# FFN1 ramp moved to token-stationary products, with the SwiGLU transposes postponed through a small work queue

A Trainium2 kernel in Tile, reviewed for correctness before it was run.

## The reference

~~~python
import jax, jax.numpy as jnp
from jax import lax
import numpy as np
D_MODEL = 2048
BATCH = 1
SEQ = 256
DEPTH = 1
CHUNK = 64
D_MIX = D_MODEL
D_MLSTM = D_MIX // 2
MLSTM_HEADS = 4
MLSTM_HEAD_DIM = D_MLSTM // MLSTM_HEADS
D_RGLRU = D_MIX - D_MLSTM
RG_BLOCKS = 8
RG_BLOCK_DIM = D_RGLRU // RG_BLOCKS
CONV_WIDTH = 4
RG_C = 8.0
D_FF = 5632
FFN_WEIGHT = 0.5
ALPHA = float((2 * DEPTH) ** 0.25)
BETA = float((8 * DEPTH) ** -0.25)
LN_EPS = 1e-5
N_SUBLAYERS = 3
IN_COLS = 4 * D_MLSTM + 2 * MLSTM_HEADS + 2 * D_RGLRU
kernel_name = "hybrid_mlstm_rglru_macaron_block"
def _layer_norm(x, gain=None, bias=None):
    xf = x.astype(jnp.float32)
    mu = xf.mean(-1, keepdims=True)
    var = jnp.square(xf - mu).mean(-1, keepdims=True)
    y = (xf - mu) * lax.rsqrt(var + LN_EPS)
    if gain is not None:
        y = y * gain.astype(jnp.float32) + bias.astype(jnp.float32)
    return y.astype(x.dtype)
def _swiglu(u, w13, w2):
    g, v = jnp.split(u @ w13, 2, axis=-1)
    return (jax.nn.silu(g) * v) @ w2
def _mlstm(q, k, v, i_pre, f_pre):
    B, S, H, Dh = q.shape
    nc = S // CHUNK
    def to_chunks(t):
        t = t.astype(jnp.float32).reshape((B, nc, CHUNK, H) + t.shape[3:])
        return jnp.moveaxis(jnp.moveaxis(t, 1, 0), 3, 2)
    qc = to_chunks(q)
    kc = to_chunks(k) * (Dh ** -0.5)
    vc = to_chunks(v)
    li = to_chunks(i_pre)
    lf = to_chunks(jax.nn.log_sigmoid(f_pre.astype(jnp.float32)))
    tri = jnp.tril(jnp.ones((CHUNK, CHUNK), dtype=bool))
    def step(carry, xs):
        C, n, m = carry
        qb, kb, vb, lib, lfb = xs
        b = jnp.cumsum(lfb, axis=-1)
        d = b[..., :, None] - b[..., None, :] + lib[..., None, :]
        d = jnp.where(tri, d, -jnp.inf)
        inter = b + m[..., None]
        m_t = jnp.maximum(inter, d.max(-1))
        w_intra = jnp.exp(d - m_t[..., None])
        w_inter = jnp.exp(inter - m_t)
        s = jnp.einsum('bhtd,bhsd->bhts', qb, kb) * w_intra
        num = (w_inter[..., None] * jnp.einsum('bhtd,bhde->bhte', qb, C)
               + jnp.einsum('bhts,bhse->bhte', s, vb))
        den = w_inter * jnp.einsum('bhtd,bhd->bht', qb, n) + s.sum(-1)
        h = num / jnp.maximum(jnp.abs(den), jnp.exp(-m_t))[..., None]
        b_last = b[..., -1]
        w_log = b_last[..., None] - b + lib
        m_new = jnp.maximum(b_last + m, w_log.max(-1))
        decay = jnp.exp(b_last + m - m_new)
        w_s = jnp.exp(w_log - m_new[..., None])
        C = decay[..., None, None] * C + jnp.einsum('bhs,bhsd,bhse->bhde', w_s, kb, vb)
        n = decay[..., None] * n + jnp.einsum('bhs,bhsd->bhd', w_s, kb)
        return (C, n, m_new), h
    init = (jnp.zeros((B, H, Dh, Dh), jnp.float32),
            jnp.zeros((B, H, Dh), jnp.float32),
            jnp.zeros((B, H), jnp.float32))
    _, hs = lax.scan(step, init, (qc, kc, vc, li, lf))
    hs = jnp.transpose(hs, (1, 0, 3, 2, 4)).reshape(B, S, H, Dh)
    return hs.astype(v.dtype)
def _causal_depthwise_conv(x, w, b):
    S = x.shape[1]
    xp = jnp.pad(x, ((0, 0), (CONV_WIDTH - 1, 0), (0, 0)))
    y = b
    for tap in range(CONV_WIDTH):
        y = y + xp[:, tap:tap + S] * w[tap]
    return y
def _rg_lru(x, wa, ba, wx, bx, lam):
    B, S, C = x.shape
    xb = x.reshape(B, S, RG_BLOCKS, RG_BLOCK_DIM)
    r = jax.nn.sigmoid(jnp.einsum('bsnd,nde->bsne', xb, wa).reshape(B, S, C) + ba)
    i = jax.nn.sigmoid(jnp.einsum('bsnd,nde->bsne', xb, wx).reshape(B, S, C) + bx)
    log_a = -RG_C * r.astype(jnp.float32) * jax.nn.softplus(-lam.astype(jnp.float32))
    a = jnp.exp(log_a)
    u = jnp.sqrt(-jnp.expm1(2.0 * log_a)) * (i * x).astype(jnp.float32)
    def combine(left, right):
        a1, b1 = left
        a2, b2 = right
        return a1 * a2, a2 * b1 + b2
    _, h = lax.associative_scan(combine, (a, u), axis=1)
    return h.astype(x.dtype)
def setup_inputs(seed: int = 0) -> dict:
    key = jax.random.key(seed)
    ks = jax.random.split(key, 24)
    nrm = jax.random.normal
    f32 = jnp.float32
    x = nrm(ks[0], (BATCH, SEQ, D_MODEL), f32)
    c = nrm(ks[1], (BATCH, D_MODEL), f32)
    w_ada = nrm(ks[2], (DEPTH, D_MODEL, N_SUBLAYERS * 3 * D_MODEL), f32) * D_MODEL ** -0.5
    b_ada = 0.01 * nrm(ks[3], (DEPTH, N_SUBLAYERS * 3 * D_MODEL), f32)
    ffn1_w13 = nrm(ks[4], (DEPTH, D_MODEL, 2 * D_FF), f32) * D_MODEL ** -0.5
    ffn1_w2 = nrm(ks[5], (DEPTH, D_FF, D_MODEL), f32) * (D_FF ** -0.5 * BETA)
    w_in = nrm(ks[6], (DEPTH, D_MODEL, IN_COLS), f32) * D_MODEL ** -0.5
    f_start = 4 * D_MLSTM + MLSTM_HEADS
    b_in = 0.01 * nrm(ks[7], (DEPTH, IN_COLS), f32)
    b_in = b_in.at[:, f_start:f_start + MLSTM_HEADS].add(
        jnp.linspace(3.0, 6.0, MLSTM_HEADS, dtype=f32))
    mlstm_norm_g = 1.0 + 0.02 * nrm(ks[8], (DEPTH, MLSTM_HEADS, MLSTM_HEAD_DIM), f32)
    rg_conv_w = nrm(ks[9], (DEPTH, CONV_WIDTH, D_RGLRU), f32) * CONV_WIDTH ** -0.5
    rg_conv_b = 0.01 * nrm(ks[10], (DEPTH, D_RGLRU), f32)
    rg_wa = nrm(ks[11], (DEPTH, RG_BLOCKS, RG_BLOCK_DIM, RG_BLOCK_DIM), f32) * RG_BLOCK_DIM ** -0.5
    rg_ba = 0.01 * nrm(ks[12], (DEPTH, D_RGLRU), f32)
    rg_wx = nrm(ks[13], (DEPTH, RG_BLOCKS, RG_BLOCK_DIM, RG_BLOCK_DIM), f32) * RG_BLOCK_DIM ** -0.5
    rg_bx = 0.01 * nrm(ks[14], (DEPTH, D_RGLRU), f32)
    a_pow = jax.random.uniform(ks[15], (DEPTH, D_RGLRU), f32, 0.9, 0.999)
    p = a_pow ** (1.0 / RG_C)
    rg_lambda = jnp.log(p) - jnp.log1p(-p)
    w_out = nrm(ks[16], (DEPTH, D_MIX, D_MODEL), f32) * (D_MIX ** -0.5 * BETA)
    ffn2_w13 = nrm(ks[17], (DEPTH, D_MODEL, 2 * D_FF), f32) * D_MODEL ** -0.5
    ffn2_w2 = nrm(ks[18], (DEPTH, D_FF, D_MODEL), f32) * (D_FF ** -0.5 * BETA)
    ln_g = 1.0 + 0.02 * nrm(ks[19], (DEPTH, N_SUBLAYERS, D_MODEL), f32)
    ln_b = 0.01 * nrm(ks[20], (DEPTH, N_SUBLAYERS, D_MODEL), f32)
    return {"x": x, "c": c, "w_ada": w_ada, "b_ada": b_ada,
            "ffn1_w13": ffn1_w13, "ffn1_w2": ffn1_w2,
            "w_in": w_in, "b_in": b_in, "mlstm_norm_g": mlstm_norm_g,
            "rg_conv_w": rg_conv_w, "rg_conv_b": rg_conv_b,
            "rg_wa": rg_wa, "rg_ba": rg_ba, "rg_wx": rg_wx, "rg_bx": rg_bx,
            "rg_lambda": rg_lambda, "w_out": w_out,
            "ffn2_w13": ffn2_w13, "ffn2_w2": ffn2_w2,
            "ln_g": ln_g, "ln_b": ln_b}
def reference(x, c, w_ada, b_ada, ffn1_w13, ffn1_w2, w_in, b_in, mlstm_norm_g,
              rg_conv_w, rg_conv_b, rg_wa, rg_ba, rg_wx, rg_bx, rg_lambda, w_out,
              ffn2_w13, ffn2_w2, ln_g, ln_b):
    B, S, _ = x.shape
    H, Dh = MLSTM_HEADS, MLSTM_HEAD_DIM
    for l in range(DEPTH):
        mod = (jax.nn.silu(c) @ w_ada[l] + b_ada[l]).reshape(B, N_SUBLAYERS, 3, D_MODEL)
        shift, scale, gate = mod[:, :, 0], mod[:, :, 1], mod[:, :, 2]
        def modulate(h, s):
            return _layer_norm(h) * (1.0 + scale[:, s, None, :]) + shift[:, s, None, :]
        y = _swiglu(modulate(x, 0), ffn1_w13[l], ffn1_w2[l])
        x = _layer_norm(ALPHA * x + FFN_WEIGHT * gate[:, 0, None, :] * y, ln_g[l, 0], ln_b[l, 0])
        u = modulate(x, 1)
        proj = u @ w_in[l] + b_in[l]
        q, k, v, o, i_pre, f_pre, x_rg, g_rg = jnp.split(
            proj, [D_MLSTM, 2 * D_MLSTM, 3 * D_MLSTM, 4 * D_MLSTM,
                   4 * D_MLSTM + H, 4 * D_MLSTM + 2 * H,
                   4 * D_MLSTM + 2 * H + D_RGLRU], axis=-1)
        h_m = _mlstm(q.reshape(B, S, H, Dh), k.reshape(B, S, H, Dh),
                     v.reshape(B, S, H, Dh), i_pre, f_pre)
        h_m = (_layer_norm(h_m) * mlstm_norm_g[l]).reshape(B, S, D_MLSTM) * jax.nn.sigmoid(o)
        x_rg = _causal_depthwise_conv(x_rg, rg_conv_w[l], rg_conv_b[l])
        h_r = _rg_lru(x_rg, rg_wa[l], rg_ba[l], rg_wx[l], rg_bx[l], rg_lambda[l])
        h_r = h_r * jax.nn.gelu(g_rg)
        y = jnp.concatenate([h_m, h_r], axis=-1) @ w_out[l]
        x = _layer_norm(ALPHA * x + gate[:, 1, None, :] * y, ln_g[l, 1], ln_b[l, 1])
        y = _swiglu(modulate(x, 2), ffn2_w13[l], ffn2_w2[l])
        x = _layer_norm(ALPHA * x + FFN_WEIGHT * gate[:, 2, None, :] * y, ln_g[l, 2], ln_b[l, 2])
    return x
_drawn_inputs = setup_inputs
def setup_inputs(seed=0):
    import zlib
    import numpy as np
    out = dict(_drawn_inputs(seed))
    spreads = {}
    factors = {'b_ada': 4.294,
     'mlstm_norm_g': 8.0,
     'rg_conv_b': 8.0,
     'rg_ba': 8.0,
     'rg_bx': 8.0,
     'ln_b': 2.912}
    for name, (base, spread) in spreads.items():
        noise = np.random.default_rng([zlib.crc32(name.encode()), seed]).standard_normal(out[name].shape)
        drawn = base * np.exp(spread * noise) if base else spread * noise
        out[name] = __import__('jax').numpy.asarray(drawn.astype(out[name].dtype))
    for name, factor in factors.items():
        out[name] = (out[name] * factor).astype(out[name].dtype)
    return out
~~~

## The kernel before

This version passed the check below.

Parts that the change does not touch are left out, as marked.

~~~python
from contextlib import ExitStack, contextmanager
from itertools import chain
import numpy as np
import concourse.bass as bass
import concourse.tile as tile
from concourse import mybir
from concourse._compat import with_exitstack
from concourse.masks import make_identity
F32 = mybir.dt.float32
F32R = mybir.dt.float32r
AF = mybir.ActivationFunctionType
ALU = mybir.AluOpType
P = 128
D = 2048
S = 256
KT = D // P
NT = S // P
DFF = 5632
NFF = DFF // P
H = 4
DH = 256
CW = 4
RG_C = 8.0
ALPHA = float(2.0 ** 0.25)
EPS = 1e-5
GRP = 8
STAGES = (2, 2, 4, 4, 4)
RAMP = 24
EARLY = (0, 1, 2)
RAMP_RATE = (0.67, 1.34, 0.67, 0.67, 0.9)
FFN1_RATE = 0.85
MIX_RATE = 0.55
FFN2_RATE = 0.3
MOD_ACT = (3, 2)
SLOT = 2176
AFF = 1536
NORM_DVE = 1024
@with_exitstack
def block_kernel(ctx: ExitStack, tc: tile.TileContext, a: dict, out: bass.AP):
    nc = tc.nc
    cst = ctx.enter_context(tc.tile_pool(name="cst", bufs=1))
    big = ctx.enter_context(tc.tile_pool(name="big", bufs=1))
    wp = ctx.enter_context(tc.tile_pool(name="wp", bufs=1))
    psp = ctx.enter_context(tc.tile_pool(name="psp", bufs=8, space=bass.MemoryType.PSUM))
    sm = ctx.enter_context(tc.tile_pool(name="sm", bufs=4))
    ph = ctx.enter_context(tc.tile_pool(name="ph", bufs=1))
    def slot(name, dtype=F32):
        return ph.tile([P, SLOT], dtype, tag="slot", bufs=6, name=name)
    def spare():
        return [slot(w, F32R)[:, 0:2048] for w in ("sh", "sl")]
    def bank(name):
        return psp.tile([P, 512], F32, tag="ps", name=name)
    def raw_tile(name):
        return wp.tile([P, 2048], F32, tag="raw", bufs=4, name=name)
    credit = [0.0, 0.0]
    fine = [False]
    def load(src, name, into=None):
        tick()
        raw = raw_tile("r" + name)
        nc.sync.dma_start(raw, src)
        return raw, name, into
    def split(tile, act, low):
        raw, name, into = tile
        hi, lo = into() if into else [wp.tile([P, 2048], F32R, tag=w, bufs=3, name=w[0] + name) for w in ("hi", "lo")]
        step = 512 if fine[0] else 2048
        cols = [slice(c, c + step) for c in range(0, 2048, step)]
        for w in cols:
            act.copy(cut(hi, w), like(raw[:, w], hi))
        for w in cols:
            low.tensor_sub(cut(lo, w), like(raw[:, w], lo), cut(hi, w).bitcast(F32))
        return hi, lo
    def load_w(src, name, into=None):
        return split(load(src, name, into), nc.scalar, nc.vector)
    def cut(t, w):
        return t[:, w] if len(t.shape) == 2 else t[:, w.start // P:w.stop // P, :]
    def like(ap, t):
        return ap if len(t.shape) == 2 else ap.rearrange("p (a b) -> p a b", b=P)
    class Pinned:
        def __init__(self, engine):
            self.engine = engine
            self.last = None
        def __getattr__(self, op):
            def issue(*args, **kw):
                self.last = getattr(self.engine, op)(*args, **kw)
                tc.keep_in_program_order(self.last)
                return self.last
            return issue
    V, A, G, T = (Pinned(e) for e in (nc.vector, nc.scalar, nc.gpsimd, nc.tensor))
    @contextmanager
    def behind():
        with ExitStack() as stack:
            for e in (V, A, G):
                stack.enter_context(tc.issue_after(e.last.ins))
            yield
    ident = cst.tile([P, P], F32, name="ident")
    make_identity(nc, ident)
    mhalf = cst.tile([P, 1], F32, name="mhalf")
    nc.gpsimd.memset(mhalf, -0.5)
    def rows_of(ps, col):
        for k in range(4):
            nc.tensor.matmul(ps[:, k * P:(k + 1) * P], col[:, k:k + 1].to_broadcast([P, P]), ident,
                             start=True, stop=True)
    scb = big.tile([P, D], F32, name="scb")
    sc = cst.tile([P, KT], F32, name="sc")
    nc.scalar.dma_start(sc, a["c"])
    nc.scalar.activation(sc, sc, AF.Silu)
    for n in range(4):
        ps = bank(f"pc{n}")
        rows_of(ps, sc[:, 4 * n:4 * n + 4])
        nc.scalar.copy(scb[:, n * 512:(n + 1) * 512], ps)
    x = big.tile([P, NT, D], F32, name="x")
    u2 = big.tile([P, KT, 2, S], F32R, name="u2")
    uh, ul = u2[:, :, 0, :], u2[:, :, 1, :]
    badac = cst.tile([P, 3, 3, KT], F32, name="badac")
    adac = cst.tile([P, 3, 3, KT], F32, name="adac")
    modc = adac[:, :, 0:2, :]
    gate = big.tile([P, D], F32, name="gate")
# ... lines 118 to 127 left out
    def tick():
        credit[0] += credit[1]
        while todo and credit[0] >= 1.0:
            credit[0] -= 1.0
            ada_tile()
    def gate_rows(s, weight):
        for n in range(4):
            ps = bank(f"adag{s}{n}")
            rows_of(ps, adac[:, s, 2, 4 * n:4 * n + 4])
            nc.scalar.mul(gate[:, n * 512:(n + 1) * 512], ps, weight)
    def rstd_of(var, name):
        v = sm.tile([P, 1], F32, tag="ve", name="ve" + name)
        nc.gpsimd.tensor_scalar_add(v, var, EPS)
        r = sm.tile([P, 1], F32, tag="rs", name="rs" + name)
        nc.gpsimd.tensor_tensor(r, v, mhalf, op=ALU.pow)
        return r
    def stats_of(src, name):
        st = sm.tile([P, 4, 6], F32, tag="st", name="st" + name)
        for n in range(4):
            nc.vector.bn_stats(st[:, n, :], src[:, n * 512:(n + 1) * 512])
        return st
    def aggr(st, name):
        mv = sm.tile([P, 2], F32, tag="mv", name="mv" + name)
        nc.vector.bn_aggr(mv, st.rearrange("p a b -> p (a b)"))
        return mv, rstd_of(mv[:, 1:2], name)
    def moments(st, nm):
        mv, r = aggr(st, nm)
        b = sm.tile([P, 1], F32, tag="nb", name="nb" + nm)
        nc.scalar.mul(b, mv[:, 0:1], -1.0)
        nc.scalar.activation(b, b, AF.Copy, scale=r)
        return mv, r, b
    def normed(st, t, n, nm, on_vector=0):
        mv, r, b = moments(st, nm)
        for k in range(0, D, 512):
            c = slice(k, k + 512)
            if k < on_vector:
                nc.vector.tensor_scalar(n[:, c], x[:, t, c], mv[:, 0:1], r, op0=ALU.subtract, op1=ALU.mult)
            else:
                nc.scalar.activation(n[:, c], x[:, t, c], AF.Identity, bias=b, scale=r)
    def modulate(s, ns, k0, k):
        for kt in range(k0, k0 + k, 2):
            w = min(2, k0 + k - kt)
            ps = bank(f"tu{s}_{kt}")
            for j in range(w):
                for t in range(NT):
                    nc.tensor.transpose(ps[:, j * S + t * P:j * S + (t + 1) * P],
                                        ns[t][:, (kt + j) * P:(kt + j + 1) * P], ident)
            u = sm.tile([P, 2, S], F32, tag="u", bufs=2, name=f"u{s}_{kt}")
            for j in range(w):
                nc.scalar.activation(u[:, j, :], ps[:, j * S:(j + 1) * S], AF.Identity,
                                     bias=modc[:, s, 0, kt + j:kt + j + 1],
                                     scale=modc[:, s, 1, kt + j:kt + j + 1])
            nc.scalar.copy(uh[:, kt:kt + w, :], u[:, 0:w, :])
            nc.vector.tensor_sub(ul[:, kt:kt + w, :], u[:, 0:w, :], uh[:, kt:kt + w, :].bitcast(F32))
    def ln_rows(s):
        gb = []
        for w in ("ln_g", "ln_b"):
            r = raw_tile(f"{w}{s}")
            nc.sync.dma_start(r, a[w][s:s + 1, :].to_broadcast([P, D]))
            gb.append(r)
        return gb
    def stat_w(ps, hl, w0=0, k0=0, k=KT, first=True, last=True):
        hi, lo = hl
        for j in range(k):
            w = slice(w0 + j * P, w0 + (j + 1) * P)
            st = first and j == 0
            sp = last and j == k - 1
            nc.tensor.matmul(ps, hi[:, w], uh[:, k0 + j, :], start=st, stop=False)
            nc.tensor.matmul(ps, hi[:, w], ul[:, k0 + j, :], start=False, stop=False)
            nc.tensor.matmul(ps, lo[:, w], uh[:, k0 + j, :], start=False, stop=sp)
    def stat_u(ps, hl):
        hi, lo = hl
        for k in range(KT):
            w = slice(k * P, (k + 1) * P)
            nc.tensor.matmul(ps, hi[:, w], u2[:, k].rearrange("p w b -> p (w b)"), start=k == 0, stop=False)
            nc.tensor.matmul(ps[:, 0:S], lo[:, w], uh[:, k, :], start=False, stop=k == KT - 1)
    def mov_t(ps, hl, acth, actl, k0, t, first, last):
        hi, lo = hl
        tk = slice(t * P, (t + 1) * P)
        for j in range(4):
            w = slice(j * 512, (j + 1) * 512)
            o = like(ps, hi)
            nc.tensor.matmul(o, acth[:, k0 + j, tk], cut(hi, w), start=first and j == 0, stop=False)
            nc.tensor.matmul(o, acth[:, k0 + j, tk], cut(lo, w), start=False, stop=False)
            nc.tensor.matmul(o, actl[:, k0 + j, tk], cut(hi, w), start=False, stop=last and j == 3)
    def mov_w(pss, hl, acth, actl, k0, first, last):
        for t in range(NT):
            mov_t(pss[t], hl, acth, actl, k0, t, first, last)
    def half(t):
        return lambda: [u[:, :, t * P:(t + 1) * P] for u in (uh, ul)]
    def rows(k):
        return lambda: [u2[:, i:i + 4].rearrange("p a w b -> p (a w b)") for i in (k, k + 4)]
    def residual(s, t, n, y, sts):
        c = slice(n * 512, (n + 1) * 512)
        g = sm.tile([P, 512], F32, tag="gy", bufs=2, name=f"gy{s}{t}{n}")
        nc.vector.tensor_mul(g, y, gate[:, c])
        (nc.gpsimd if sts else nc.vector).tensor_add(x[:, t, c], x[:, t, c], g)
        if sts:
            nc.vector.bn_stats(sts[t][:, n, :], x[:, t, c])
    def scale_x():
        for t in range(NT):
            A.mul(x[:, t, :], x[:, t, :], ALPHA)
    def rstd_in_order(var, nm, sign=1.0):
        v = sm.tile([P, 1], F32, tag="ve", name="ve" + nm)
        G.tensor_scalar(v, var, sign, EPS, op0=ALU.mult, op1=ALU.add)
        r = sm.tile([P, 1], F32, tag="rs", name="rs" + nm)
        G.tensor_tensor(r, v, mhalf, op=ALU.pow)
        return r
    def boundary(s, ps, hls, order, mm, sts, following):
        cs = [slice(c, c + 512) for c in range(0, D, 512)]
        ready = ()
        if following:
            tiles, nm, ready, in_slots = following
            fw = {k: load(tiles[k], f"{nm}{k}", spare if k in in_slots else None) for k in ready}
        g, b = ln_rows(s)
        if following:
            late = [k for k in range(4) if k not in ready]
            fw.update((k, load(tiles[k], f"{nm}{k}")) for k in late)
            sbt = sm.tile([P, 2], F32, tag="sb", bufs=1, name=f"sb{s}")
            sb, sbs = sbt[:, 0:1], sbt[:, 1:2]
        def products(t):
            for n in order[t]:
                if (t, n) not in ps:
                    ps[t, n] = bank(f"tl{s}{t}{n}")
                mm(ps[t, n], t, n)
        def take(t, n):
            gy = sm.tile([P, 512], F32, tag="gy", bufs=2, name=f"gy{s}{t}{n}")
            V.tensor_mul(gy, ps[t, n], gate[:, cs[n]])
            yield
            V.tensor_add(x[:, t, cs[n]], x[:, t, cs[n]], gy)
# ... lines 258 to 260 left out
        def norm(t):
            mv = sm.tile([P, 2], F32, tag="mv", name=f"mvp{s}{t}")
            V.bn_aggr(mv, sts[t].rearrange("p a b -> p (a b)"))
            r = rstd_in_order(mv[:, 1:2], f"p{s}{t}")
            sq = sm.tile([P, 2, 4], F32, tag="sq", bufs=2, name=f"sq{s}{t}")
# ... lines 266 to 268 left out
            for n, c in enumerate(cs):
                if following:
                    V.scalar_tensor_tensor(x[:, t, c], x[:, t, c], r, b[:, c], op0=ALU.mult, op1=ALU.add,
                                           accum_out=sq[:, 0, n:n + 1])
                    junk = sm.tile([P, 512], F32, tag="u", bufs=2, name=f"junk{s}{t}{n}")
# ... lines 274 to 279 left out
            if following:
                tot = sm.tile([P, 4], F32, tag="tot", bufs=2, name=f"tot{s}{t}")
# ... lines 282 to 286 left out
                nm_ = sm.tile([P, 2], F32, tag="nb", name=f"nbn{s}{t}")
# ... lines 288 to 297 left out
        def turned(t, n, k):
            pt = bank(f"tu{s}{t}_{k}")
            for j in range(4):
                T.transpose(pt[:, j * P:(j + 1) * P], n[:, (4 * k + j) * P:(4 * k + j + 1) * P], ident)
            return pt
        def u_of(t, pt, k, u=None):
            whole = u is not None
            if not whole:
                u = sm.tile([P, 4, P], F32, tag="u", bufs=2, name=f"u{s}{t}_{k}")
# ... lines 307 to 311 left out
        def split_u(t, u, k):
            tk = slice(t * P, (t + 1) * P)
            A.copy(uh[:, 4 * k:4 * k + 4, tk], u)
            V.tensor_sub(ul[:, 4 * k:4 * k + 4, tk], u, uh[:, 4 * k:4 * k + 4, tk].bitcast(F32))
        def whole_t(ps, raw, u, last):
            for j in range(4):
                nc.tensor.matmul(ps, u[:, j, :], raw[:, cs[j]], start=False, stop=last and j == 3)
# ... lines 319 to 339 left out
        many = len(order[1]) > 1
        one = norm(0)
        other = chain(takes(1, order[1]), norm(1))
        run(one, 8)
        run(other, many)
        run(one)
        run(other, many)
        n0 = slot(f"n{s}0")[:, 0:D]
        n1 = slot(f"n{s}1")[:, 0:D]
        ps0, ps1 = bank(f"{nm}0"), bank(f"{nm}1")
        pss += [ps0, ps1]
        un = {k: n0[:, cs[k - 2]].rearrange("p (a b) -> p a b", b=P) for k in late}
        n_of(0, n0, 0)
# ... lines 353 to 355 left out
        pt[1] = turned(0, n0, 1)
        def first(k):
            if k in late:
                whole_t(ps0, fw[k][0], un[k], k == 3)
            else:
                mov_t(ps0, fw[k], uh, ul, k * 4, 0, k == 0, k == 3)
        for k in range(4):
            run(other, 4)
            u_of(0, pt[k], k, un.get(k))
            if k < 2:
                n_of(0, n0, k + 2)
            if k:
                first(k - 1)
            if k < 2:
                pt[k + 2] = turned(0, n0, k + 2)
# ... lines 371 to 373 left out
        pt[0] = turned(1, n1, 0)
        first(3)
        pt[1] = turned(1, n1, 1)
        rest = list(late)
        for k in range(4):
# ... lines 379 to 381 left out
            if rest:
                fw[rest[0]] = split(fw[rest[0]], A, V)
                rest.pop(0)
            if k:
                mov_t(ps1, fw[k - 1], uh, ul, (k - 1) * 4, 1, k == 1, False)
            if k < 2:
                pt[k + 2] = turned(1, n1, k + 2)
        for k in late:
            split_u(0, un[k], k)
        mov_t(ps1, fw[3], uh, ul, 12, 1, False, True)
        fine[0] = False
        nxt.append(pss)
    def new_stats(s):
        return [sm.tile([P, 4, 6], F32, tag="sts", bufs=2, name=f"sts{s}{t}") for t in range(NT)]
    def ffn(s, w13, w2, start, following=None):
        yacc = [slot(f"yacc{t}")[:, 0:D] for t in range(NT)]
        groups = [list(range(g, min(g + GRP, NFF))) for g in range(0, NFF, GRP)]
        hts = {}
        evac = []
        b0 = RAMP // 4 if start else 0
        sts = new_stats(s)
        def new_h(gi):
            hts[gi] = [slot(f"{w}{gi}", F32R)[:, 0:GRP * S].rearrange("p (a b) -> p a b", a=GRP) for w in ("hth", "htl")]
        def rows_block(b, pg=None):
            i = 8 * (b - b0)
            if pg is None:
                pg = [bank(f"fg{s}{b}{t}") for t in range(NT)]
                for k in range(4):
                    mov_w(pg, load_w(w13[i + k], f"fg{s}_{b}{k}"), uh, ul, k * 4, k == 0, k == 3)
            pv = [bank(f"fv{s}{b}{t}") for t in range(NT)]
            for k in range(4):
                mov_w(pv, load_w(w13[i + 4 + k], f"fv{s}_{b}{k}"), uh, ul, k * 4, k == 0, k == 3)
            if 4 * b // GRP not in hts:
                new_h(4 * b // GRP)
            hth, htl = hts[4 * b // GRP]
            i = 4 * b % GRP
            for t in range(NT):
                tk = slice(t * P, (t + 1) * P)
                sg = sm.tile([P, 512], F32, tag="u", bufs=2, name=f"sg{s}{b}{t}")
                nc.scalar.activation(sg, pg[t], AF.Silu)
                nc.vector.tensor_mul(sg, sg, pv[t])
                ps = bank(f"th{b}{t}")
                for j in range(4):
                    nc.tensor.transpose(ps[:, j * P:(j + 1) * P], sg[:, j * P:(j + 1) * P], ident)
                ps = ps.rearrange("p (a b) -> p a b", a=4)
                nc.scalar.copy(hth[:, i:i + 4, tk], ps)
                nc.vector.tensor_sub(htl[:, i:i + 4, tk], ps, hth[:, i:i + 4, tk].bitcast(F32))
        def swiglu(j, g, v, nm):
            sg = sm.tile([P, 512], F32, tag="u", bufs=2, name="sg" + nm)
            nc.scalar.activation(sg, g, AF.Silu)
            nc.vector.tensor_mul(sg, sg, v)
            hth, htl = hts[j // GRP]
            i = j % GRP
            dh = hth[:, i:i + 2, :].rearrange("p a b -> p (a b)")
            nc.scalar.copy(dh, sg)
            nc.vector.tensor_sub(htl[:, i:i + 2, :].rearrange("p a b -> p (a b)"), sg, dh.bitcast(F32))
        quads = RAMP // 2
        room = [r[:, 1024 * i:1024 * (i + 1)] for r in (*yacc, gate) for i in range(2)] + [None] * 2
        room += [x[:, i // 2, 1024 * (i % 2):1024 * (i % 2 + 1)] for i in range(quads - 8)]
        part = [r is not None and (r[:, 0:512], r[:, 512:1024]) for r in room]
        def ramp(ns):
            kept = {}
            n_w = k0 = 0
            ns, rest = ns()
            for st, k in enumerate(STAGES):
                credit[:] = 0.0, RAMP_RATE[st]
                first, last = st == 0, st == len(STAGES) - 1
                if last:
                    new_h(0)
                    new_h(1)
                per = 4 // k
                held = {}
                hls = {}
                def tile_of(q):
                    nonlocal n_w
                    if q // per not in hls:
                        hls[q // per] = load_w(a["w13_r"][n_w], f"ra{n_w}")
                        n_w += 1
                    return hls[q // per]
                def banks(q):
                    if q in (6, 7):
                        if first:
                            kept[q] = (bank(f"kg{q}"), bank(f"kv{q}"))
                        return kept[q]
                    return bank(f"rg{st}_{q}"), bank(f"rv{st}_{q}")
                def products(q, pss, j0, nj, one):
                    hl = tile_of(q)
                    for i in range(4):
                        a0, a1 = j0 == 0, j0 + nj == k
                        if q in kept:
                            a0, a1 = a0 and first, a1 and last
                        if one or q in kept:
                            a0, a1 = a0 and i % 2 == 0, a1 and i % 2 == 1
                        stat_w(pss[i // 2][:, (i % 2) * S:(i % 2 + 1) * S], hl,
                               (((q % per) * 4 + i) * k + j0) * P, k0 + j0, nj, a0, a1)
                if first:
                    ada_until(0, 1, 0)
                    fine[0] = True
                    tile_of(0)
                    fine[0] = False
                    modulate(0, ns, 0, 1)
                    for q in EARLY:
                        held[q] = banks(q)
                        products(q, held[q], 0, 1, True)
                        if q == EARLY[0]:
                            rest()
                    ada_until(0, 1, 1)
                    modulate(0, ns, 1, 1)
                for q in range(quads):
                    if q == quads - per and not last:
                        k1 = k0 + k
                        ada_until(0, 1, k1 + STAGES[st + 1] - 1)
                        modulate(0, ns, k1, STAGES[st + 1])
                    if q in held:
                        pss = held[q]
                        products(q, pss, 1, k - 1, True)
                    else:
                        tile_of(q)
                        pss = banks(q)
                        products(q, pss, 0, k, False)
                    if q not in kept:
                        for ps, p in zip(pss, part[q]):
                            if first:
                                nc.scalar.copy(p, ps)
                            else:
                                nc.vector.tensor_add(p, p, ps)
                    if last and q < 8:
                        swiglu(2 * q, *(kept.get(q) or part[q]), f"r{q}")
                k0 += k
        def g1(gi):
            grp = groups[gi]
            if start and gi == 2:
                new_h(gi)
                for q in range(8, quads):
                    swiglu(2 * q, *part[q], f"r{q}")
                with tc.issue_after(evac[-1].ins):
                    nc.scalar.dma_start(bq, a["b_s"])
                    nc.scalar.dma_start(rgp, a["rgp"])
                for t in range(NT):
                    nc.scalar.dma_start(x[:, t, :], a["x"][t * P:(t + 1) * P, :])
                scale_x()
                return
            for b in range(grp[0] // 4, grp[-1] // 4 + 1):
                if b or start:
                    rows_block(b)
        def g2(gi):
            grp = groups[gi]
            hth, htl = hts[gi]
            nk = len(grp) // 4
            for n in range(4):
                c = slice(n * 512, (n + 1) * 512)
                pss = [bank(f"py{gi}_{n}_{t}") for t in range(NT)]
                for k in range(nk):
                    kg = grp[0] // 4 + k
                    mov_w(pss, load_w(w2[kg * 4 + n], f"w2{s}_{kg}_{n}"), hth, htl, k * 4,
                          k == 0, k == nk - 1)
                for t in range(NT):
                    if gi == 0:
                        evac.append(nc.scalar.copy(yacc[t][:, c], pss[t]))
                    else:
                        nc.vector.tensor_add(yacc[t][:, c], yacc[t][:, c], pss[t])
        ps_last = {}
        def g2_kept(gi):
            hth, htl = hts[gi]
            for t in range(NT):
                for n in range(4):
                    ps_last[t, n] = bank(f"tl{s}{t}{n}")
            for n in range(4):
                for k in range(2):
                    hl = load_w(w2[(2 * gi + k) * 4 + n], f"w2{s}_{2 * gi + k}_{n}")
                    for t in range(NT):
                        mov_t(ps_last[t, n], hl, hth, htl, k * 4, t, k == 0, False)
        done = 0
        if start is not None:
            ramp(start)
            credit[:] = 0.0, FFN1_RATE
            done = 2
            g2(0)
        else:
            pg = nxt.pop()
            credit[:] = -2.0, FFN2_RATE
            rows_block(0, pg)
        for gi in range(done, len(groups)):
            g1(gi)
            if gi == 2 and not start:
                scale_x()
            if gi == len(groups) - 2:
                ada_until(s, 2, KT - 1)
                gate_rows(s, 0.5)
            if gi == len(groups) - 1:
                g2_kept(gi - 1)
            elif gi:
                g2(gi - 1)
                if gi == len(groups) - 2:
                    credit[:] = 0.0, 0.0
                    for t in range(NT):
                        for n in range(4):
                            residual(s, t, n, yacc[t][:, n * 512:(n + 1) * 512], None)
        if following:
            ada_until(s + 1, 1, KT - 1)
        hth, htl = hts[len(groups) - 1]
        credit[:] = 0.0, 0.0
        fine[0] = True
        hls = [load_w(w2[(NFF // 4 - 1) * 4 + n], f"w2{s}l{n}", (spare, half(0), half(1), None)[n]) for n in range(4)]
        boundary(s, ps_last, hls, ((0, 1, 2, 3), (3, 0, 1, 2)),
                 lambda ps, t, n: mov_t(ps, hls[n], hth, htl, 0, t, False, True), sts, following)
    def log1p_exp_neg(dst, src, z, q):
        nc.vector.scalar_tensor_tensor(z, src, -1.0, src, op0=ALU.mult, op1=ALU.max)
# ... lines 590 to 599 left out
    bq = cst.tile([P, 33], F32, name="bq")
    rgp = cst.tile([P, 8, 8], F32, name="rgp")
    spt = cst.tile([P, 5, 8], F32, name="spt")
# ... lines 603 to 610 left out
    def mixer(following):
# ... lines 612 to 614 left out
        def causal():
            nc.gpsimd.memset(msk, 0.0)
            nc.gpsimd.affine_select(out=msk, in_=msk, compare_op=ALU.is_ge, fill=-1e30, base=0,
                                    pattern=[[1, S]], channel_multiplier=-1)
        def proj(i0, n, dst, after=None):
            for i in range(n):
                ps = bank(f"pj{i0 + i}")
                stat_u(ps, load_w(a["w_s"][i0 + i], f"s{i0 + i}"))
                nc.scalar.activation(dst[:, i, -S:], ps[:, 0:S], AF.Identity, bias=bq[:, i0 + i:i0 + i + 1])
                nc.vector.tensor_add(dst[:, i, -S:], dst[:, i, -S:], ps[:, S:])
                if after and i in after:
                    after[i]()
        def brow(src, c, name):
            r = sm.tile([P, 512], F32, tag="gy", bufs=2, name=name)
            nc.scalar.dma_start(r, src[:, c].to_broadcast([P, 512]))
            return r
        for n in range(2):
            c = slice(n * 512, (n + 1) * 512)
            w = [a["w_vo"][8 + n * 4 + k] for k in range(4)]
            if n == 0:
                pss = nxt.pop()
                credit[:] = -2.0, MIX_RATE
                og = slot("og")[:, 0:2048].rearrange("p (t d) -> p t d", t=NT)
            else:
                pss = [bank(f"po{n}{t}") for t in range(NT)]
                for k in range(4):
                    mov_w(pss, load_w(w[k], f"o{n}{k}"), uh, ul, k * 4, k == 0, k == 3)
            with behind():
                bias = brow(a["b_vo"], slice(1024 + n * 512, 1024 + (n + 1) * 512), f"bo{n}")
                gain = brow(a["mng"], c, f"gn{n}")
                for t in range(NT):
# ... lines 646 to 659 left out
        gcol = sm.tile([P, 64], F32, tag="gcol", bufs=1, name="gcol")[:, 0:8]
        emc = sm.tile([P, 8], F32, tag="emc", bufs=1, name="emc")
# ... lines 662 to 698 left out
        def recurrence():
            for n in range(0, 8, 2):
# ... lines 701 to 705 left out
                sq = sm.tile([P, 2, S], F32, tag="u", bufs=2, name=f"sq{n}")
# ... lines 707 to 713 left out
        def rg_out():
            for n in range(0, 8, 2):
                b = slice(n, n + 2)
                t2 = sm.tile([P, 2, S], F32, tag="u", bufs=2, name=f"t2{n}")
# ... lines 718 to 765 left out
        def head_out(h, dw):
            for t in range(NT):
# ... lines 768 to 772 left out
                rd = sm.tile([P, 1], F32, tag="rd", name="rd" + nm)
# ... lines 774 to 777 left out
                st = sm.tile([P, 6], F32, tag="hst", name="hst" + nm)
                nc.vector.bn_stats(st, pn[:, 0:DH])
                mv = sm.tile([P, 2], F32, tag="hmv", name="hmv" + nm)
                nc.vector.bn_aggr(mv, st)
                ve = sm.tile([P, 1], F32, tag="hve", name="hve" + nm)
# ... lines 783 to 799 left out
        pss = {}
        def out_tile(n, k, first, last):
            if first:
                pss[n] = [bank(f"pw{n}{t}") for t in range(NT)]
            ah, al = (uh, ul) if k < 2 else (rh, rl)
            mov_w(pss[n], load_w(a["w_out"][k * 4 + n], f"wo{n}{k}"), ah, al, k % 2 * 4, first, last)
            if last:
                for t in range(NT):
                    residual(s, t, n, pss[n][t], sts)
        dws = {}
        for h in range(H):
            qt_ = sm.tile([P, 2, S], F32, tag="u", bufs=2, name=f"qt{h}")
# ... lines 812 to 816 left out
            qts = qt_
        out_tile(0, 2, True, False)
        head_out(H - 2, dws[H - 2])
        dws[H - 1] = head(H - 1, qts)
        out_tile(0, 3, False, False)
        head_out(H - 1, dws[H - 1])
        out_tile(1, 2, True, False)
        for h in range(H):
            head_split(h)
        out_tile(1, 3, False, False)
        for n in range(2):
            out_tile(n, 0, False, False)
            out_tile(n, 1, False, True)
        for i, k in enumerate((2, 3, 0, 1)):
            out_tile(2, k, i == 0, i == 3)
        ada_until(2, 1, KT - 1)
        credit[:] = 0.0, 0.0
        fine[0] = True
        order = ((2, 3, 0, 1), (2, 0, 3, 1))
        hls = {k: load_w(a["w_out"][k * 4 + 3], f"wo3{k}", {1: rows(8), 3: spare}.get(k)) for k in order[0]}
        def last(ps, t, n):
            for i, k in enumerate(order[t]):
                ah, al = (uh, ul) if k < 2 else (rh, rl)
                mov_t(ps, hls[k], ah, al, k % 2 * 4, t, i == 0, i == 3)
        boundary(s, {}, hls, ((3,), (3,)), last, sts, following)
    def start():
        for t in range(NT):
# ... lines 844 to 849 left out
        def norm(c):
            for t in range(NT):
                mv, r, b = mom[t]
                nc.scalar.activation(n0[t][:, c], x[:, t, c], AF.Identity, bias=b, scale=r)
        norm(slice(0, STAGES[0] * P))
        return n0, lambda: norm(slice(STAGES[0] * P, D))
    nxt = []
    ffn(0, a["w13_1"], a["w2_1"], start, (a["w_vo"][8:12], "o0", (0, 2, 1), (2,)))
    softplus_lambda()
    mixer((a["w13_2"][0:4], "fg", (0, 1), (1,)))
    ffn(2, a["w13_2"], a["w2_2"], None)
def _ada_tiles():
    out = [(0, j, kt) for kt in range(KT) for j in range(2)] + [(0, 2, kt) for kt in range(KT)]
    out += [(1, j, kt) for kt in range(KT) for j in range(2)] + [(1, 2, kt) for kt in range(KT)]
    out += [(2, j, kt) for kt in range(KT) for j in range(2)] + [(2, 2, kt) for kt in range(KT)]
    return out
def _cols(w):
    k, n = w.shape
    return np.ascontiguousarray(w.reshape(k // P, P, n // P, P).transpose(2, 1, 0, 3)).reshape(n // P, P, k)
def _rows(w):
    k, n = w.shape
    return np.ascontiguousarray(w.reshape(k // 512, 4, P, n // 512, 512).transpose(0, 3, 2, 1, 4)).reshape(
        k // 512, n // 512, P, 2048)
def _chan(v):
    return np.ascontiguousarray(v.reshape(-1, P).T)
def _layout(x, c, w_ada, b_ada, ffn1_w13, ffn1_w2, w_in, b_in, mlstm_norm_g, rg_conv_w, rg_conv_b, rg_wa, rg_ba,
            rg_wx, rg_bx, rg_lambda, w_out, ffn2_w13, ffn2_w2, ln_g, ln_b):
    o = {}
    o["x"] = np.ascontiguousarray(x[0])
    o["c"] = _chan(c[0])
    w = w_ada[0].reshape(D, 3, 3, KT, P).transpose(1, 2, 3, 4, 0)
    o["w_ada"] = np.stack([w[t] for t in _ada_tiles()])
    o["b_ada"] = _chan(b_ada[0])
    for i, (w13, w2) in enumerate(((ffn1_w13, ffn1_w2), (ffn2_w13, ffn2_w2)), 1):
        o[f"w13_{i}"] = np.concatenate([
            _rows(np.ascontiguousarray(w13[0][:, c + v:c + v + 512])).reshape(-1, P, 2048)
            for c in range(RAMP * P if i == 1 else 0, DFF, 512) for v in (0, DFF)])
        o[f"w2_{i}"] = _rows(w2[0]).reshape(-1, P, 2048)
    w = ffn1_w13[0].reshape(KT, P, 2, NFF, P)[:, :, :, :RAMP].reshape(KT, P, 2, RAMP // 2, 2, P)
    k0, tiles = 0, []
    for k in STAGES:
        t = w[k0:k0 + k].transpose(3, 1, 2, 4, 0, 5).reshape(RAMP * k // 8, 4 // k, P, 4 * k * P)
        tiles.append(t.transpose(0, 2, 1, 3).reshape(-1, P, 2048))
        k0 += k
    o["w13_r"] = np.concatenate(tiles)
    w, b = w_in[0], b_in[0]
    wif = np.zeros((D, P), w.dtype)
    bif = np.zeros((P,), b.dtype)
    for j in range(2):
        wif[:, 32 * j:32 * j + 4] = w[:, 4096 + 4 * j:4100 + 4 * j]
        bif[32 * j:32 * j + 4] = b[4096 + 4 * j:4100 + 4 * j]
    order = [slice(4104, 5128), slice(5128, 6152), slice(1024, 2048), slice(0, 1024)]
    o["w_s"] = np.concatenate([_cols(wif)] + [_cols(np.ascontiguousarray(w[:, r])) for r in order])
    o["b_s"] = _chan(np.concatenate([bif] + [b[r] for r in order]))
    o["w_vo"] = np.concatenate([
        _rows(np.ascontiguousarray(w[:, r])).transpose(1, 0, 2, 3).reshape(8, P, 2048)
        for r in (slice(2048, 3072), slice(3072, 4096))])
    o["b_vo"] = np.ascontiguousarray(b[2048:4096].reshape(1, 2048))
    o["mng"] = np.ascontiguousarray(mlstm_norm_g[0].reshape(1, 1024))
    o["rgp"] = np.ascontiguousarray(np.stack(
        [_chan(rg_conv_w[0, t]) for t in range(CW)] +
        [_chan(r[0]) for r in (rg_conv_b, rg_ba, rg_bx, rg_lambda)], 1))
    o["wax"] = np.ascontiguousarray(np.concatenate([rg_wa[0], rg_wx[0]]).transpose(1, 0, 2))
    o["w_out"] = _rows(w_out[0]).reshape(-1, P, 2048)
    o["ln_g"] = np.ascontiguousarray(ln_g[0])
    o["ln_b"] = np.ascontiguousarray(ln_b[0])
    return o
def kernel(**inputs):
    import concourse.bacc as _bacc
    from concourse.bass_utils import run_bass_kernel_spmd as _run
    arrays = {f"in_{k}": v for k, v in _layout(**{k: np.asarray(v) for k, v in inputs.items()}).items()}
    nc = _bacc.Bacc("TRN2", target_bir_lowering=False, num_devices=1)
    aps = {k[3:]: nc.dram_tensor(k, v.shape, mybir.dt.from_np(v.dtype), kind="ExternalInput").ap()
           for k, v in arrays.items()}
    o = nc.dram_tensor("out_dram", (S, D), F32, kind="ExternalOutput").ap()
    with tile.TileContext(nc, schedule_with_timeline_sim=True) as tc:
        block_kernel(tc, aps, o)
    r = _run(nc, [arrays], core_ids=[0])
    return np.asarray(r.results[0]["out_dram"]).reshape(1, S, D)
~~~

## The change

The ramp of the first feed-forward block now keeps the activations stationary and streams the weights in 512-column units, alternating gate and value, so every product has a full 512-column moving operand. `w13_r` is packed again to match, and the K stages become 2, 3, 3, 4, 4. The SwiGLU step of ramp and steady blocks is shared in `gated`. Its transposes wait in `pend` until two more weight tiles of products have been issued, so the tensor engine need not idle while ScalarE and VectorE finish the gating.

~~~diff
--- before.py
+++ after.py
@@ -23,13 +23,13 @@
 RG_C = 8.0
 ALPHA = float(2.0 ** 0.25)
 EPS = 1e-5
 GRP = 8
-STAGES = (2, 2, 4, 4, 4)
+STAGES = (2, 3, 3, 4, 4)
 RAMP = 24
 EARLY = (0, 1, 2)
-RAMP_RATE = (0.67, 1.34, 0.67, 0.67, 0.9)
-FFN1_RATE = 0.85
+RAMP_RATE = (1.0, 0.67, 0.89, 0.67, 0.6)
+FFN1_RATE = 0.6
 MIX_RATE = 0.55
 FFN2_RATE = 0.3
 MOD_ACT = (3, 2)
 SLOT = 2176
@@ -208,12 +208,26 @@
             w = slice(j * 512, (j + 1) * 512)
             o = like(ps, hi)
             nc.tensor.matmul(o, acth[:, k0 + j, tk], cut(hi, w), start=first and j == 0, stop=False)
             nc.tensor.matmul(o, acth[:, k0 + j, tk], cut(lo, w), start=False, stop=False)
-            nc.tensor.matmul(o, actl[:, k0 + j, tk], cut(hi, w), start=False, stop=last and j == 3)
+            mm = nc.tensor.matmul(o, actl[:, k0 + j, tk], cut(hi, w), start=False, stop=last and j == 3)
+        return mm
+    pend = []
+    def later(tiles, work):
+        pend.append([tiles, work])
+    def tile_done(mm):
+        for p in pend:
+            p[0] -= 1
+        while pend and pend[0][0] <= 0:
+            with tc.issue_after(mm.ins):
+                pend.pop(0)[1]()
+    def flush():
+        while pend:
+            pend.pop(0)[1]()
     def mov_w(pss, hl, acth, actl, k0, first, last):
         for t in range(NT):
-            mov_t(pss[t], hl, acth, actl, k0, t, first, last)
+            mm = mov_t(pss[t], hl, acth, actl, k0, t, first, last)
+        tile_done(mm)
     def half(t):
         return lambda: [u[:, :, t * P:(t + 1) * P] for u in (uh, ul)]
     def rows(k):
         return lambda: [u2[:, i:i + 4].rearrange("p a w b -> p (a w b)") for i in (k, k + 4)]
@@ -412,34 +426,32 @@
             for k in range(4):
                 mov_w(pv, load_w(w13[i + 4 + k], f"fv{s}_{b}{k}"), uh, ul, k * 4, k == 0, k == 3)
             if 4 * b // GRP not in hts:
                 new_h(4 * b // GRP)
+            gated(b, pg, pv)
+        def gated(b, g, v):
             hth, htl = hts[4 * b // GRP]
             i = 4 * b % GRP
+            sgs = []
             for t in range(NT):
-                tk = slice(t * P, (t + 1) * P)
                 sg = sm.tile([P, 512], F32, tag="u", bufs=2, name=f"sg{s}{b}{t}")
-                nc.scalar.activation(sg, pg[t], AF.Silu)
-                nc.vector.tensor_mul(sg, sg, pv[t])
-                ps = bank(f"th{b}{t}")
-                for j in range(4):
-                    nc.tensor.transpose(ps[:, j * P:(j + 1) * P], sg[:, j * P:(j + 1) * P], ident)
-                ps = ps.rearrange("p (a b) -> p a b", a=4)
-                nc.scalar.copy(hth[:, i:i + 4, tk], ps)
-                nc.vector.tensor_sub(htl[:, i:i + 4, tk], ps, hth[:, i:i + 4, tk].bitcast(F32))
-        def swiglu(j, g, v, nm):
-            sg = sm.tile([P, 512], F32, tag="u", bufs=2, name="sg" + nm)
-            nc.scalar.activation(sg, g, AF.Silu)
-            nc.vector.tensor_mul(sg, sg, v)
-            hth, htl = hts[j // GRP]
-            i = j % GRP
-            dh = hth[:, i:i + 2, :].rearrange("p a b -> p (a b)")
-            nc.scalar.copy(dh, sg)
-            nc.vector.tensor_sub(htl[:, i:i + 2, :].rearrange("p a b -> p (a b)"), sg, dh.bitcast(F32))
-        quads = RAMP // 2
-        room = [r[:, 1024 * i:1024 * (i + 1)] for r in (*yacc, gate) for i in range(2)] + [None] * 2
-        room += [x[:, i // 2, 1024 * (i % 2):1024 * (i % 2 + 1)] for i in range(quads - 8)]
-        part = [r is not None and (r[:, 0:512], r[:, 512:1024]) for r in room]
+                nc.scalar.activation(sg, g[t], AF.Silu)
+                nc.vector.tensor_mul(sg, sg, v[t])
+                sgs.append(sg)
+            def turn():
+                for t in range(NT):
+                    tk = slice(t * P, (t + 1) * P)
+                    ps = bank(f"th{b}{t}")
+                    for j in range(4):
+                        nc.tensor.transpose(ps[:, j * P:(j + 1) * P], sgs[t][:, j * P:(j + 1) * P], ident)
+                    ps = ps.rearrange("p (a b) -> p a b", a=4)
+                    nc.scalar.copy(hth[:, i:i + 4, tk], ps)
+                    nc.vector.tensor_sub(htl[:, i:i + 4, tk], ps, hth[:, i:i + 4, tk].bitcast(F32))
+            later(2, turn)
+        units = RAMP // 2
+        room = [r[:, 512 * i:512 * (i + 1)] for r in (*yacc, gate) for i in range(4)]
+        room += [x[:, i // 4, 512 * (i % 4):512 * (i % 4 + 1)] for i in range(8)]
+        part = [None, None] + [room[2 * i:2 * i + 2] for i in range(units - 2)]
         def ramp(ns):
             kept = {}
             n_w = k0 = 0
             ns, rest = ns()
@@ -448,83 +460,90 @@
                 first, last = st == 0, st == len(STAGES) - 1
                 if last:
                     new_h(0)
                     new_h(1)
-                per = 4 // k
                 held = {}
                 hls = {}
-                def tile_of(q):
+                def tile_of(i):
                     nonlocal n_w
-                    if q // per not in hls:
-                        hls[q // per] = load_w(a["w13_r"][n_w], f"ra{n_w}")
+                    if i not in hls:
+                        hls[i] = load_w(a["w13_r"][n_w], f"ra{n_w}")
                         n_w += 1
-                    return hls[q // per]
+                    return hls[i]
                 def banks(q):
-                    if q in (6, 7):
+                    if q < 2:
                         if first:
-                            kept[q] = (bank(f"kg{q}"), bank(f"kv{q}"))
+                            kept[q] = [bank(f"kp{q}{t}") for t in range(NT)]
                         return kept[q]
-                    return bank(f"rg{st}_{q}"), bank(f"rv{st}_{q}")
-                def products(q, pss, j0, nj, one):
-                    hl = tile_of(q)
-                    for i in range(4):
-                        a0, a1 = j0 == 0, j0 + nj == k
-                        if q in kept:
-                            a0, a1 = a0 and first, a1 and last
-                        if one or q in kept:
-                            a0, a1 = a0 and i % 2 == 0, a1 and i % 2 == 1
-                        stat_w(pss[i // 2][:, (i % 2) * S:(i % 2 + 1) * S], hl,
-                               (((q % per) * 4 + i) * k + j0) * P, k0 + j0, nj, a0, a1)
+                    return [bank(f"rp{st}_{q}{t}") for t in range(NT)]
+                def products(q, pss, j0, nj):
+                    a0, a1 = j0 == 0, j0 + nj == k
+                    if q in kept:
+                        a0, a1 = a0 and first, a1 and last
+                    for j in range(j0, j0 + nj):
+                        tile_of((q * k + j) // 4)
+                    for t in range(NT):
+                        tk = slice(t * P, (t + 1) * P)
+                        for j in range(j0, j0 + nj):
+                            hi, lo = tile_of((q * k + j) // 4)
+                            w = slice((q * k + j) % 4 * 512, (q * k + j) % 4 * 512 + 512)
+                            nc.tensor.matmul(pss[t], uh[:, k0 + j, tk], hi[:, w], start=a0 and j == j0, stop=False)
+                            nc.tensor.matmul(pss[t], uh[:, k0 + j, tk], lo[:, w], start=False, stop=False)
+                            mm = nc.tensor.matmul(pss[t], ul[:, k0 + j, tk], hi[:, w], start=False,
+                                                  stop=a1 and j == j0 + nj - 1)
+                    return mm
                 if first:
                     ada_until(0, 1, 0)
                     fine[0] = True
                     tile_of(0)
                     fine[0] = False
                     modulate(0, ns, 0, 1)
                     for q in EARLY:
                         held[q] = banks(q)
-                        products(q, held[q], 0, 1, True)
+                        products(q, held[q], 0, 1)
                         if q == EARLY[0]:
                             rest()
                     ada_until(0, 1, 1)
                     modulate(0, ns, 1, 1)
-                for q in range(quads):
-                    if q == quads - per and not last:
+                for q in range(units):
+                    if q == units - 2 and not last:
                         k1 = k0 + k
                         ada_until(0, 1, k1 + STAGES[st + 1] - 1)
                         modulate(0, ns, k1, STAGES[st + 1])
                     if q in held:
                         pss = held[q]
-                        products(q, pss, 1, k - 1, True)
+                        mm = products(q, pss, 1, k - 1)
                     else:
-                        tile_of(q)
                         pss = banks(q)
-                        products(q, pss, 0, k, False)
+                        mm = products(q, pss, 0, k)
+                    tile_done(mm)
                     if q not in kept:
                         for ps, p in zip(pss, part[q]):
                             if first:
                                 nc.scalar.copy(p, ps)
                             else:
                                 nc.vector.tensor_add(p, p, ps)
-                    if last and q < 8:
-                        swiglu(2 * q, *(kept.get(q) or part[q]), f"r{q}")
+                    if last and q % 2 and q < 8:
+                        gated(q // 2, *(kept.get(i) or part[i] for i in (q - 1, q)))
                 k0 += k
         def g1(gi):
             grp = groups[gi]
             if start and gi == 2:
                 new_h(gi)
-                for q in range(8, quads):
-                    swiglu(2 * q, *part[q], f"r{q}")
+                gated(4, part[8], part[9])
+                later(4, lambda: (gated(5, part[10], part[11]), fetch()))
+                return
+            for b in range(grp[0] // 4, grp[-1] // 4 + 1):
+                if b or start:
+                    rows_block(b)
+        def fetch():
+            if True:
                 with tc.issue_after(evac[-1].ins):
                     nc.scalar.dma_start(bq, a["b_s"])
                     nc.scalar.dma_start(rgp, a["rgp"])
                 for t in range(NT):
                     nc.scalar.dma_start(x[:, t, :], a["x"][t * P:(t + 1) * P, :])
                 scale_x()
-                return
-            for b in range(grp[0] // 4, grp[-1] // 4 + 1):
-                if b or start:
-                    rows_block(b)
         def g2(gi):
             grp = groups[gi]
             hth, htl = hts[gi]
             nk = len(grp) // 4
@@ -556,8 +575,9 @@
             ramp(start)
             credit[:] = 0.0, FFN1_RATE
             done = 2
             g2(0)
+            flush()
         else:
             pg = nxt.pop()
             credit[:] = -2.0, FFN2_RATE
             rows_block(0, pg)
@@ -884,12 +904,12 @@
         o[f"w13_{i}"] = np.concatenate([
             _rows(np.ascontiguousarray(w13[0][:, c + v:c + v + 512])).reshape(-1, P, 2048)
             for c in range(RAMP * P if i == 1 else 0, DFF, 512) for v in (0, DFF)])
         o[f"w2_{i}"] = _rows(w2[0]).reshape(-1, P, 2048)
-    w = ffn1_w13[0].reshape(KT, P, 2, NFF, P)[:, :, :, :RAMP].reshape(KT, P, 2, RAMP // 2, 2, P)
+    w = ffn1_w13[0].reshape(KT, P, 2, DFF // 512, 512)[:, :, :, :RAMP // 4]
     k0, tiles = 0, []
     for k in STAGES:
-        t = w[k0:k0 + k].transpose(3, 1, 2, 4, 0, 5).reshape(RAMP * k // 8, 4 // k, P, 4 * k * P)
+        t = w[k0:k0 + k].transpose(3, 2, 0, 1, 4).reshape(RAMP * k // 8, 4, P, 512)
         tiles.append(t.transpose(0, 2, 1, 3).reshape(-1, P, 2048))
         k0 += k
     o["w13_r"] = np.concatenate(tiles)
     w, b = w_in[0], b_in[0]
~~~

## The check

The check is the build for the chip, then a run in the instruction-level simulator with its race detector on. The run must end, and the outputs must be finite and agree with the reference within bounds. The ways it can end:

A. it passes
B. a data race: two accesses to the same memory (SBUF, PSUM or DRAM) that nothing orders, a PSUM bank conflict among them
C. a semaphore race: a wait that different increments can meet, or an increment or clear that is not ordered with a wait and can change what the wait sees
D. deadlock or hang: instructions wait on each other for ever, whether the build finds the cycle, the simulator stops, or the run times out
E. NaN or inf turns up in an output or on the way
F. wrong values: finite, but they differ from the reference by more than the check allows
G. a read of memory that was never written or still holds another tile's data, or an access out of bounds
H. the build refuses the kernel: no space, an operand or instruction that the hardware rules do not allow, or a check of the builder such as low-precision accumulation
I. the chip stops the program with an error

## The review, before the run

**Packing and indices.** `_layout` orders a stage as (block, g/v, k, P, 512) and packs four slabs per tile. This matches `tile_of((q * k + j) // 4)` and column `(q * k + j) % 4 * 512`. A stage has 12k slabs, so 3k tiles, which equals `RAMP * k // 8`. First requests for tiles are monotone, also for k=3, so `n_w` stays in step. At most two hi/lo pairs are live against three buffers. The stages sum to 16. Safe.

**PSUM.** Units 0 and 1 keep four banks and EARLY holds six, leaving two for `modulate`. Each (q, t) owns a whole bank. `start` is set only on the first matmul of its group, and kept units start only in the first stage. By the Trainium skill's PSUM page, `first_mm` clears a whole bank per quadrant, so one group per bank is sound.

**Partial sums.** Ten units need twenty 512-column pieces: eight in `yacc`, four in `gate`, eight in `x`. `gate_rows`, the `evac` copies and the reload of `x` in `fetch` all come after the `gated` calls that read those pieces. Safe.

**Queue counts, ramp and middle.**
- In the last stage, `gated` at q=1, 3, 5, 7 is followed by its `turn` at q=3, 5, 7, 9. All of `hts[0]` and `hts[1]` is written before `g2(0)`, so the new `flush()` there finds nothing.
- In group 2, `turn` 4 runs at tile 2 of `g2(1)`, the lambda at tile 4 and `turn` 5 at tile 6 of eight.
- Blocks 6 to 9 are turned on the second `mov_w` of the next `rows_block` or of `g2`.

**Queue counts, tail.** This is the place that deserves the least trust. There are six groups, and the last one is block 10 alone. `rows_block(10)` ends with `gated`, which queues `later(2, turn)`. The loop then takes `g2_kept(gi - 1)`, which calls `mov_t` directly. Only `mov_w` and the ramp call `tile_done`, so the count stays at 2. No `flush()` follows.

The code then takes `hth, htl = hts[len(groups) - 1]` and hands them to `boundary`, whose products are again `mov_t`. These products read `hts[5]`, whose only writers, the copy and subtraction inside `turn`, have not been issued.

In FFN1 the next `mov_w` calls are those of the mixer's `po1` banks. The second one pops `turn` for block 10, long after its consumer. In FFN2 nothing pops it at all.

**Slots.** The two `sg` tiles of block 10 occupy both buffers of tag `u` (`bufs=2`). They cannot be released before the transposes in `turn`. `boundary` needs the same tag for `junk` and for the `u` tiles that feed `uh`/`ul`.

The late transposes are ordered by `tc.issue_after(mm.ins)` behind a mixer matmul that reads `uh`/`ul`. The cycle is: `junk`/`u` wait for an `sg` slot, the slot waits for the transposes, the transposes wait for `mm`, `mm` waits for `uh`/`ul`, and those wait for `u`. Two buffers cannot break it, and reordering cannot either, because the edge to `mm` is explicit. The scheduler should find this at build.

The same omission could be reported first as a read of the unwritten `hts[5]`, if the builder objects at that operand. A simulator NaN would come only after a successful build. A pass would need a hidden `tile_done` or `flush`, and the `ffn` body is shown whole with no such call on this path.

**Numerics.** The hi/lo three-product scheme is unchanged, and the transposes use the same fp32 identity path as the old `rows_block`.

Chances: A 4%, B 1%, C 1%, D 52%, E 4%, F 3%, G 28%, H 6%, I 1%.

Forecast: D.

## The result

The version deadlocked.

~~~text
DeadlockException: Deadlock detected!
Tile ro11_5456 (needed by I-5457, InstDMACopy from kernel.py::60) is waiting for a slot of tag 'raw' of pool 'wp' (bufs=4); all of that tag's slots are held by ln_b0_4954, ln_g0_4952, ro03_4956, ro10_5426.
Tile junk000_5116 (needed by I-5117, InstActivation from kernel.py::84) is waiting for a slot of tag 'u' of pool 'sm' (bufs=2); all of that tag's slots are held by sg0100_4645, sg0101_4648.
If the tiles on a line above must be live at the same time, raise bufs= for their tag or give some of them another tag.
  line 945, in kernel: with tile.TileContext(nc, schedule_with_timeline_sim=True) as tc:
~~~

## The repair

A later version passed the same check. Against the failing version:

~~~diff
--- before.py
+++ after.py
@@ -556,26 +556,24 @@
                           k == 0, k == nk - 1)
                 for t in range(NT):
                     if gi == 0:
                         evac.append(nc.scalar.copy(yacc[t][:, c], pss[t]))
                     else:
                         nc.vector.tensor_add(yacc[t][:, c], yacc[t][:, c], pss[t])
         ps_last = {}
         def g2_kept(gi):
             hth, htl = hts[gi]
-            for t in range(NT):
-                for n in range(4):
+            for n in range(4):
+                for t in range(NT):
                     ps_last[t, n] = bank(f"tl{s}{t}{n}")
-            for n in range(4):
                 for k in range(2):
                     hl = load_w(w2[(2 * gi + k) * 4 + n], f"w2{s}_{2 * gi + k}_{n}")
-                    for t in range(NT):
-                        mov_t(ps_last[t, n], hl, hth, htl, k * 4, t, k == 0, False)
+                    mov_w([ps_last[t, n] for t in range(NT)], hl, hth, htl, k * 4, k == 0, False)
         done = 0
         if start is not None:
             ramp(start)
             credit[:] = 0.0, FFN1_RATE
             done = 2
             g2(0)
             flush()
         else:
             pg = nxt.pop()
~~~

## Why

**The fault.** The change postpones the transposes that fill `hth`/`htl` and lets only `tile_done` or `flush` issue them. `tile_done` is called by `mov_w` and by the ramp. `g2_kept` was left calling `mov_t` directly, and so does `boundary`.

NFF is 44 and GRP is 8, so there are six groups and the last holds block 10 alone. `rows_block(10)` ends in `gated`, which writes two `sg` tiles and queues `later(2, turn)`. `g2_kept` and `boundary` then issue products without lowering the count. In FFN1 the next `mov_w` calls shown are the mixer's for n=1: k=0 takes the count from 2 to 1, and k=1 takes it to 0.

**The message in code order.** The name patterns identify every tile.
1. `sg0100` and `sg0101` are s=0, block 10, t=0 and 1. They take both `u` slots.
2. `boundary` loads `ln_g0` and `ln_b0`, then its late weight tile `ro03`. These hold three of the four `raw` slots.
3. `junk000` is the first piece of `norm(0)` and needs a `u` slot.
4. `ro10`, the mixer's n=1, k=0 weight, holds the fourth `raw` slot.
5. `ro11`, n=1, k=1, needs a `raw` slot.
6. `turn` for block 10 is traced last, under `tc.issue_after(mm.ins)`, where `mm` is a product of the tile loaded as `ro11`.

So `junk000` waits for the earlier `sg` tiles. Their last readers are the transposes in `turn`. Those wait for `mm`, and `mm` needs `ro11`. `ro11` waits for holders that include `ln_b0`, whose last readers are in `norm(0)` and `norm(1)`. Parts of `norm` are left out, so which read was still outstanding is not shown; the pinned order of the engines makes it likely that one stood behind the blocked activation on `junk000`. A second path closes the same loop: `mm` reads `uh`/`ul`, which `boundary` fills through further `u` tiles.

A second defect lies under the deadlock. `boundary` is given `hts[5]` before any instruction that writes it has been traced. In FFN2 the shown code has no later `mov_w` or `flush`, so block 10 would never be turned.

**The repair.** The line that cures it is `mov_w([ps_last[t, n] for t in range(NT)], ...)`. `g2_kept` now makes eight counted calls, and the second one (n=0, k=1) issues `turn`. The `sg` slots come free and `hts[5]` is written before `boundary` in code order, in both FFNs. Both defects go, so this is a cure and not a silencing.

Moving the `bank(...)` calls inside the n loop leaves the order of first writes as it was, n then t. Since a tile takes its slot at its first write, that move does not look necessary. It was not run separately. The rest of the first change (stages, packing, rates, partial sums) is untouched in the version that passed.

The tool's hint to raise `bufs=` for `u` might have removed this wait, but `hts[5]` would still have been read before it was written (not run). A `flush()` ahead of `g2_kept(gi - 1)` should also work (not run). After `g2_kept` it would come too late: `ps_last` then holds all eight banks of tag `ps` until `boundary`, and `turn` needs two of them.

**Not settled.** The message does not say why `ro10` was still held. Nor does it show whether the read of unwritten `hts[5]` would have been refused had the build gone on.

## On a chip

The deadlock is found while the kernel is built, so no program reaches a chip. If only the slots were enlarged, the code shows the last products reading `hts[5]` before anything writes it; this rests on the code and was not run.

## The review in hindsight

The review was right, in cause and in letter. The deciding step was asking who calls `tile_done` at the tail: "`g2_kept(gi - 1)`, which calls `mov_t` directly. Only `mov_w` and the ramp call `tile_done`, so the count stays at 2." It then counted the two `sg` tiles against `bufs=2` and named `junk` as the waiter, which the message confirms with `junk000`, `sg0100` and `sg0101`.

It closed the cycle through `uh`/`ul` and did not look at tag `raw`. The message reports `ro11` stuck behind `ln_g0`, `ln_b0`, `ro03` and `ro10`. Four `raw` buffers, against two long-lived norm rows and one late weight tile in `boundary`, could have been counted from the code too. The `uh`/`ul` link is also there in the code, so this is an addition rather than an error.

The 28% on G reflected the second defect, the read of `hts[5]` before its writer is traced. That defect is real in the code, but the build stopped at the deadlock first.

## What to carry to other kernels

When work is put in a queue that only certain helpers drain, list every call site that uses the helper's inner function instead, and count the drains between the last enqueue and the first consumer. Do it above all for the last trip of a loop, where the code often takes another path. A postponed reader also keeps its input tiles' slots, so compare those tiles with `bufs` for every later user of the tag before the drain. If the postponed work also writes what the consumer reads, more buffers do not repair the order.
